# A change to a kernel

A Trainium2 kernel in raw Bass. Each change is traced through the code before it is run; then its result is given, and at the end why.

## The inputs

From the reference program:

~~~python
D_MODEL = 1024
BATCH = 1
SEQ = 512
DEPTH = 2
N_EVEN = (DEPTH + 1) // 2
N_ODD = DEPTH // 2
A_HEADS = 8
HEAD_DIM = 64
A_WIDTH = A_HEADS * HEAD_DIM
ATTN_BLOCK = 128
B_WIDTH = D_MODEL // 2
B_BLOCKS = 8
B_BLOCK_DIM = B_WIDTH // B_BLOCKS
CONV_WIDTH = 4
RG_C = 8.0
IN_AB = 3 * A_WIDTH + A_HEADS + 2 * B_WIDTH
C_WIDTH = 2 * D_MODEL
C_GROUPS = 8
C_GROUP_DIM = C_WIDTH // C_GROUPS
C_CHUNK = 128
MEM_LEN = 256
X_HEADS = 4
X_HEAD_DIM = D_MODEL // X_HEADS
N_GROUPS = 4
EXPERTS_PER_GROUP = 8
N_EXPERTS = N_GROUPS * EXPERTS_PER_GROUP
TOP_K = 2
D_EXPERT = D_MODEL // 2
EPS = 1e-6
kernel_name = "hybrid_fox_rglru_gmlp_hmoe"
~~~

The reference program's inputs, by name, type and shape:

~~~text
x: float32 [1, 512, 1024]
mem: float32 [1, 256, 1024]
norm_mix: float32 [2, 1024]
norm_cross: float32 [2, 1024]
norm_mem: float32 [2, 1024]
norm_ffn: float32 [2, 1024]
ab_w_in: float32 [1, 1024, 2568]
ab_f_bias: float32 [1, 8]
ab_q_gain: float32 [1, 64]
ab_k_gain: float32 [1, 64]
ab_conv_w: float32 [1, 4, 512]
ab_conv_b: float32 [1, 512]
ab_wa: float32 [1, 8, 64, 64]
ab_ba: float32 [1, 512]
ab_wx: float32 [1, 8, 64, 64]
ab_bx: float32 [1, 512]
ab_lambda: float32 [1, 512]
ab_w_out: float32 [1, 1024, 1024]
c_w_in: float32 [1, 1024, 4096]
c_b_in: float32 [1, 4096]
c_v_gain: float32 [1, 2048]
c_w_s: float32 [1, 8, 128, 128]
c_b_s: float32 [1, 8, 128]
c_w_out: float32 [1, 2048, 1024]
x_wq: float32 [2, 1024, 1024]
x_wkv: float32 [2, 1024, 2048]
x_wo: float32 [2, 1024, 1024]
x_q_gain: float32 [2, 256]
x_k_gain: float32 [2, 256]
moe_wg: float32 [2, 1024, 4]
moe_bg: float32 [2, 4]
moe_we: float32 [2, 1024, 32]
moe_be: float32 [2, 32]
moe_w_gate: float32 [2, 32, 1024, 512]
moe_w_up: float32 [2, 32, 1024, 512]
moe_w_down: float32 [2, 32, 512, 1024]
~~~

## The kernel

This version passes the check below. Parts that the changes do not touch are left out, as marked.

~~~python
from contextlib import ExitStack
import concourse.bass as bass
from concourse import mybir
F32 = mybir.dt.float32
F32R = mybir.dt.float32r
U32 = mybir.dt.uint32
I32 = mybir.dt.int32
ACT = mybir.ActivationFunctionType
ALU = mybir.AluOpType
AX = mybir.AxisListType
P = 128
D = 1024
KD = D // P
T = 512
TM = T // P
MEM = 256
MM = MEM // P
LAYERS = 2
EPS = 1e-6
A_HEADS, A_DIM = 8, 64
# ... lines 21 to 23 left out
X_HEADS, X_DIM = 4, 256
# ... lines 25 to 50 left out
STAGE = 3
# ... lines 52 to 54 left out
def dense_plan():
    plan, unit = {}, 0
    for layer in range(LAYERS):
        dense = ([("in", 10), ("out", 4)] if layer % 2 == 0 else [("cin", 16), ("cout", 8)])
        for name, units in dense + [("kv", 6), ("xq", 4), ("kv3", 2), ("xo", 4)]:
# ... lines 60 to 88 left out
def first_step(name, layer, c):
    return STEP0["kv3", layer] if (name, c) == ("kv", 3) else STEP0[name, layer] + steps_of(name) * c
def round_plan():
    names, half = [], {}
    for l in range(LAYERS):
# ... lines 94 to 110 left out
        names += [("kv", l, 0), ("ncross", l, 0), ("kv", l, 1), ("ncross", l, 1), ("kv", l, 2), ("ncross", l, 2), ("ncross", l, 3)]
        names += [("xq", l, 0), ("xkT", l, 0), ("xkT", l, 1), ("xq", l, 1)]
        names += [("kv", l, 3)]
        half.update({("nmix", l, m): l for m in range(TM)})
        half.update({("ncross", l, m): 0 if m == 1 else 1 for m in range(TM)})
        half.update({("kv", l, 0): 1, ("kv", l, 1): 0, ("kv", l, 2): 1, ("xkT", l, 0): 1, ("xkT", l, 1): 1})
        names += [("xo", l, c) for c in range(2)]
        half.update({("xq", l, 0): 0, ("xq", l, 1): 1, ("kv", l, 3): 0, ("xo", l, 0): 0, ("xo", l, 1): 1})
# ... lines 119 to 131 left out
DENSE = ("in", "out", "cin", "cout", "kv", "xq", "xo")
# ... lines 133 to 138 left out
GAIN_OF = {"in": "mix", "cin": "mix", "kv": "mem", "kv3": "mem", "xq": "cross"}
# ... lines 140 to 151 left out
def program(nc, A, out):
    ctx = ExitStack()
    with ctx:
# ... lines 155 to 161 left out
        def sb(name, shape, dt=F32, over=None, skip=0):
            if over is None:
# ... lines 164 to 174 left out
        split_buf = sb("split_buf", [P, 2 * STAGE * 512])
        wh = sb("wh", [P, STAGE, 512], F32R, over="split_buf")
        wl = sb("wl", [P, STAGE, 512], F32R, over="split_buf", skip=STAGE * 2048)
        slot6 = sb("slot6", [P, UNIT], over="split_buf")
        acts = sb("acts", [P, 8192])
        ah = sb("ah", [P, KD, T], F32R, over="acts")
        al = sb("al", [P, KD, T], F32R, over="acts", skip=16384)
# ... lines 182 to 186 left out
        before = sb("before", [P, P], F32R)
# ... lines 188 to 321 left out
        ps = ctx.enter_context(nc.psum_tensor("ps", [P, 8, 512], F32))
# ... lines 323 to 330 left out
        squares = sem("squares")
        norm_rstd = sem("norm_rstd")
        var_ready, rstd_ready = sem("var_ready"), sem("rstd_ready")
        hi_ready = sem("hi_ready")
        sq_ready, sq_used = sem("sq_ready"), sem("sq_used")
# ... lines 336 to 338 left out
        S = {n: sem(n) for n in (
# ... lines 340 to 342 left out
            "rows_clear c_rows fs_done fe_done fo_done fo_copied fo_ready fo_hi fo_lo q_turned q_out s_done mx_done p_done pn_done pt_done pt_copied o_done o_hi o_copied "
# ... lines 344 to 359 left out
        def dense_unit(name, l, u):
            if name == "cout":
                c, part = divmod(u, 4)
                return kcols(A["c_w_out"][0], 512 * c, 512)[:, 4 * part:4 * part + 4], 512
            c = u // 2
            w, col = {"in": (A["ab_w_in"][0], IN_COL[c % 5]),
                      "out": (A["ab_w_out"][0], 512 * c),
                      "cin": (A["c_w_in"][0], 512 * ((c + 4) % 8)),
                      "kv": (A["x_wkv"][l], 512 * c),
                      "kv3": (A["x_wkv"][l], 512 * 3),
                      "xq": (A["x_wq"][l], 512 * c),
                      "xo": (A["x_wo"][l], 512 * c)}[name]
# ... lines 372 to 390 left out
        def thin_view(part):
            return thin_w[:, 0:KD * 2 * ROUTES].rearrange("p (k n) -> p k n", n=2 * ROUTES)[:, :, part * ROUTES:(part + 1) * ROUTES]
# ... lines 393 to 432 left out
        def split_hi(act, pos, upto):
            for t in range(pos, upto):
                unit, s = unit_of_step(t)
                if t == 0:
                    act.wait_ge(S["gains_ready"], 1)
                g = gain_of_step(t)
                if s == 0:
                    act.wait_ge(ring_full[SLOT[unit]], 16 * NTH_LOAD[unit])
                after(act, w_used, t - STAGE + 1)
                act.activation(wh[:, t % STAGE, :], ring[:, SLOT[unit], 512 * s:512 * (s + 1)],
                               ACT.Copy, **({} if g is None else dict(scale=g))).then_inc(wh_ready, 1)
            return max(pos, upto)
        def split_lo(dve, pos, upto):
            for t in range(pos, upto):
# ... lines 447 to 449 left out
                if g is None:
                    dve.tensor_tensor(wl[:, t % STAGE, :], ring[:, SLOT[unit], 512 * s:512 * (s + 1)],
                                      wh[:, t % STAGE, :].bitcast(F32), ALU.subtract).then_inc(wl_ready, 1)
                else:
                    dve.scalar_tensor_tensor(out=wl[:, t % STAGE, :], in0=ring[:, SLOT[unit], 512 * s:512 * (s + 1)], scalar=g,
                                             in1=wh[:, t % STAGE, :].bitcast(F32), op0=ALU.mult, op1=ALU.subtract)\
                       .then_inc(wl_ready, 1)
            return max(pos, upto)
# ... lines 458 to 462 left out
        N_STEPS = _steps
        items_x = [(h, i) for h in range(X_HEADS) for i in range(TM)]
        N_ITEMS = len(items_x)
        SCORES, SCORE_BANK, PT_BANK, Q_BANK, O_BANK = 3, (2, 0, 1), (4, 7), (2, 3, 2, 3, 3, 3, 3, 3), 5
        FOX_PT = (pt0, pt1, pt2, pt3)
        FOX_UNITS = [(g, j) for g in range(A_PAIRS) for j in range(TM)]
        TOPS = [(g, tiles) for g in range(A_PAIRS) for tiles in ((3, 0), (2, 1))]
# ... lines 470 to 476 left out
        def _(sp):
            def free_slot(unit, l):
                user = USED_BY[unit]
                if user is not None:
# ... lines 481 to 487 left out
                elif SLOT[unit] == RING + 1:
                    sp.wait_ge(acc_done, PLAIN["nmem", l, MM - 1] + 1)
                    sp.wait_ge(squares, nats_upto("mem", l))
# ... lines 491 to 503 left out
            for (name, l), (u0, n) in PLAN.items():
# ... lines 505 to 518 left out
                with sp.If(n > SLOTS):
                    with sp.Fori(1, PASSES) as c:
                        with sp.If(n > c * SLOTS):
                            sp.wait_ge(stage_used, STAGES * PAIRS * (l + 1))
                            with sp.Fori(0, PAIRS) as e:
                                for part, k in enumerate((0, 10, 12)):
                                    sp.wait_ge(over_step[l], c * (OVER * PAIRS) + e * OVER + (1 - OVER * PAIRS + k))
                                    for j in range(4):
                                        src, cols = expert_unit(l, e, 4 * part + j)
# ... lines 528 to 537 left out
        def _(pe):
# ... lines 539 to 542 left out
            def dense(name, l, c, hi, lo, flip=False, rows=TM, ready=None, between={}, k0=0, lead=None):
# ... lines 544 to 546 left out
                def step(k, tiles):
                    for m in tiles:
                        for i, (w, a) in enumerate(((wh, hi), (wl, hi), (wh, lo))):
                            flags = dict(start=(k == 0 and i == 0), stop=(k == steps - 1 and i == 2))
                            if flip:
                                mm = pe.matmul(ps[:, b + m, 0:T], w[:, (t0 + k) % STAGE, m * P:(m + 1) * P],
                                               a[:, k, :], **flags)
                            else:
                                mm = pe.matmul(ps[:, b + m, :], a[:, (k + k0) % steps, m * P:(m + 1) * P],
                                               w[:, (t0 + k) % STAGE, :], **flags)
                    return mm
                if lead:
                    for m in range(rows):
                        for k in range(STAGE):
# ... lines 561 to 565 left out
                for k in range(STAGE if lead else 0, steps):
# ... lines 567 to 580 left out
            def norm_T(kind, l, tiles):
                for m in tiles:
# ... lines 583 to 606 left out
            def tile_ready(kind, l, turns):
                def wait(m, k):
                    if (m, k) in turns:
                        norm_T(kind, l, [turns[m, k]])
# ... lines 611 to 613 left out
            def thin_f(l):
                b = begin(("f", l, 0))
                pe.wait_ge(S["small_lo"], 1)
                for k in range(KD):
                    for i, (part, a) in enumerate(((0, ah), (1, ah), (0, al))):
                        c = (2 * k + part) * ROUTES
# ... lines 620 to 639 left out
            def routing(l):
                n = 2 * TM * l
                def products(c, low, tiles):
                    pe.wait_ge(S["xt_lo"] if low else S["xt_hi"], n + TM * c + tiles[1])
                    cols = slice(tiles[0] * P, tiles[1] * P)
                    for k in range(4 * c, 4 * c + 4):
                        mm = pe.matmul(ps[:, 3, cols], thin_w[:, 2 * k * ROUTES:2 * k * ROUTES + P], (ah, al)[low][:, k, cols],
                                       start=(k == 0 and not low), stop=(c == 1 and k == KD - 1 and low == 1 and tiles[1] == TM))
# ... lines 648 to 678 left out
            def fox(l):
# ... lines 680 to 695 left out
                def tops(r):
                    def run():
# ... lines 698 to 701 left out
                        g, tiles = TOPS[r]
                        for t, i in enumerate(tiles):
# ... lines 704 to 707 left out
                        for t, i in enumerate(tiles):
# ... lines 709 to 735 left out
                def values(u):
# ... lines 737 to 740 left out
                    for part in range(2):
                        for e in range(2):
                            h = 2 * g + e
                            mm = pe.matmul(ps[e * A_DIM:(e + 1) * A_DIM, fox_out(g) + part, j * P:T],
                                           (v0[:, j, h * A_DIM:(h + 1) * A_DIM], ones[:, 0:A_DIM].bitcast(F32))[part], fox_pt(g, e, j),
# ... lines 746 to 748 left out
                dense("in", l, 0, ah, al, lead=tile_ready("nmix", l, {(0, 1): 1, (0, 2): 2, (1, 1): 3}),
                      between={6: lambda: thin_f(l)})
                dense("in", l, 1, ah, al)
                dense("in", l, 2, ah, al, flip=True, between={5: c_turn, 6: lambda: heads_turn("qT", qn, 1)})
                heads_turn("kT", kn, 2)
                dense("in", l, 3, ah, al, between={3: tops(0), 5: tops(1), 6: tops(2), 7: tops(3)})
                dense("in", l, 4, ah, al, flip=True,
# ... lines 756 to 773 left out
                dense("out", l, 0, ah, al, k0=4,
                      ready=lambda k: pe.wait_ge(S["rec_lo"], k + 1) if k < 4 else pe.wait_ge(S["fo_lo"], k - 3))
                pe.wait_ge(S["fo_copied"], A_PAIRS)
                dense("out", l, 1, ah, al, k0=4, between={5: lambda: norm_T("nmem", l, range(MM))})
            def gmlp(l):
# ... lines 779 to 782 left out
                dense("cin", l, 0, ah, al, lead=tile_ready("nmix", l, {(1, 0): 2, (2, 0): 3}), between={6: row})
                for c in range(1, 4):
                    dense("cin", l, c, ah, al)
                for c in range(4, 7):
                    dense("cin", l, c, ah, al, flip=True)
# ... lines 788 to 803 left out
                dense("cin", l, 7, ah, al, flip=True, between={7: spatial(0)})
# ... lines 805 to 810 left out
            def cross(l):
                nc = lambda m: lambda: norm_T("ncross", l, [m])
                dense("kv", l, 0, mh, ml, rows=MM)
                dense("kv", l, 1, mh, ml, rows=MM, between={2: nc(0)})
                dense("kv", l, 2, mh, ml, rows=MM, between={2: nc(1), 6: nc(2)})
# ... lines 816 to 826 left out
                dense("xq", l, 0, ah, al, lead=tile_ready("ncross", l, {(1, 0): 3}), between={4: k_turn(0), 6: k_turn(1)})
                dense("xq", l, 1, ah, al)
                t0, h0, q0 = N_ITEMS * l, X_HEADS * l, KD * l
# ... lines 830 to 846 left out
                def transposes(n):
                    pe.wait_ge(S["pn_done"], t0 + n + 1)
                    if n >= 2:
                        pe.wait_ge(S["pt_copied"], t0 + n - 1)
                    for j in range(MM):
                        mm = pe.transpose(ps[:, PT_BANK[n % 2], j * P:(j + 1) * P], prob[:, n % 4, j * P:(j + 1) * P],
                                          ident[:, :])
                    mm.then_inc(S["pt_done"], 1)
# ... lines 855 to 861 stand in the diff
                                           xv[:, j, h * X_DIM + half * P:h * X_DIM + (half + 1) * P], ptX[h % 2][:, j, :],
                                           start=(j == 0), stop=(j == MM - 1))
                    mm.then_inc(S["o_done"], 1)
                def turns(*js):
                    def run():
                        for j in js:
                            turn(j)
                    return run
                dense("kv", l, 3, mh, ml, rows=MM, between={1: turns(0, 1), 5: turns(2, 3)})
                scores(0)
                half_taken(pe, ("xo", l, 0), 0)
                for n in range(1, SCORES):
                    scores(n)
                half_taken(pe, ("xo", l, 0), 1)
                for n in range(N_ITEMS):
                    if n + SCORES < N_ITEMS:
                        scores(n + SCORES)
                    if n + 1 < N_ITEMS:
                        transposes(n)
                    if n % 2 and n < 8:
                        turn(4 + n // 2)
# ... lines 883 to 889 stand in the diff
                def last_values():
                    values(X_HEADS - 1)
                    heads_out(1)()
                dense("xo", l, 0, ah, al, between={0: first, 1: lambda: transposes(N_ITEMS - 1), 2: last_values, 4: heads_out(2),
                                                   6: heads_out(3)})
                dense("xo", l, 1, ah, al, between={5: lambda: first_turns(l)})
            def gather(b, bank, block):
                for kk in range(2):
# ... lines 898 to 922 left out
            def hidden_in(bank, b, r, part, w):
                for k in range(4 * part, 4 * part + 4):
# ... lines 925 to 940 left out
            def down(part, w):
                for k in range(2 * part, 2 * part + 2):
# ... lines 943 to 948 left out
            def experts(l):
# ... lines 950 to 1017 left out
                def do_hidden(q, bank, part):
                    if bank == GATE:
                        pe.wait_ge(S["xg_ready"], 4 * (b0 + q // 2) + 2 * part + 2)
                        if part == 0:
                            after(pe, S["silu_done"], q0 + q)
                    elif part == 0:
                        after(pe, S["h_ready"], q0 + q)
                        pe.wait_ge(S["wcol_ready"], q0 + q + 1)
                    w = loaded(q, 2 * bank + part)
                    hidden_in(bank, q // 2, q % 2, part, w).then_inc(stage_used, 1)
                def do_down(q, part):
                    if part == 0:
                        pe.wait_ge(S["hT_ready"], q0 + q + 1)
                        after(pe, S["y_added"], 4 * (q0 + q) - 1)
                    down(part, loaded(q, 4 + part)).then_inc(stage_used, 1)
# ... lines 1033 to 1097 left out
                with pe.If(n > SLOTS):
                    pe.wait_ge(S["y_added"], TM * PAIRS * (l + 1))
                    with pe.Fori(1, PASSES) as c:
                        with pe.If(n > c * SLOTS):
                            with pe.Fori(0, PAIRS) as e:
                                at_ = lambda k: c * (OVER * PAIRS) + e * OVER + (1 - OVER * PAIRS + k)
                                def fetched(part):
                                    pe.wait_ge(over_full[l], c * (192 * PAIRS) + e * 192 + (64 * (part + 1) - 192 * PAIRS))
# ... lines 1106 to 1154 left out
        def _(act):
            pos = [0]
            links = [0]
            def link(ins):
                links[0] += 1
                ins.then_inc(achain, 1)
                act.wait_ge(achain, links[0])
            def split(key, c, between=None):
                first = first_step(*key, c)
                for s in sorted(between or {}):
# ... lines 1165 to 1172 stand in the diff
                nsq[0] += 1
                i = KINDS.index(kind)
                act.activation(throwaway[:, :], src[:, m, :], ACT.Square, scale=float(D) ** -0.5,
                               accum_out=mean[:, i, m:m + 1]).then_inc(squares, 1)
            def x_square(event, m):
                act.wait_ge(res_added, TM * event + m + 1)
                tile_square("cross", x, m, junk)
            def x_square_after_experts(l, m):
                act.wait_ge(S["y_added"], TM * (PAIRS * (l + 1) - 1) + m + 1)
                tile_square("mix", x, m, junk)
            def tile_hi(name, dst, m, kts, k0=0):
                b = round_done(act, name)
                src = ps[:, b:b + -(-kts // 4), :].rearrange("p a (k n) -> p (a k) n", n=P)
                act.activation(dst[:, k0:k0 + kts, m * P:(m + 1) * P], src, ACT.Copy).then_inc(hi_ready, 1)
            def norm(kind, l):
                tile_hi((kind, l, 0), ah, 0, KD)
                if l == 0:
                    split_next()
                for m in range(1, TM):
                    tile_hi((kind, l, m), ah, m, KD)
            def mem_squares(l):
                act.wait_ge(S["mem_loaded"], 16 * (l + 1))
                for m in range(MM):
                    tile_square("mem", mem, m, mem_junk if l % 2 == 0 else junk)
# ... lines 1197 to 1203 stand in the diff
                    sqs[0] += 1
            def copy_out(name, dst, tiles, kind):
                b = round_done(act, name)
                act.wait_ge(norm_rstd, nats_upto(kind, name[1]))
                for m in tiles:
                    kw = dict(scale=rnorm[:, KINDS.index(kind), m:m + 1])
                    ins = act.activation(dst(m), ps[:, b + m, :], ACT.Copy, **kw)
                    if m == tiles[-1] and m == (MM if name[0] == "kv" else TM) - 1:
                        ins.then_inc(took(name), 1)
            def fox(l, square):
                act.wait_ge(consts_ready, 2)
                act.wait_ge(S["f_scaled"], 1)
                act.activation(thin_view(0)[:, :, 0:A_HEADS], wsmall[:, :, 0:A_HEADS], ACT.Copy)\
                   .then_inc(S["small_hi"], 1)
                def squares0():
                    act.wait_ge(S["negc_ready"], 1)
                    head_squares(("in", l, 0), TM, A_DIM)
# ... lines 1221 to 1227 left out
                def c_keys():
                    b = round_done(act, ("cT", l, 0))
                    act.activation(ckey[:, :], ps[:, b, 0:TM * A_HEADS], ACT.Copy).then_inc(took(("cT", l, 0)), 1)
                def q_out():
                    b = round_done(act, ("qT", l, 0))
                    for dst in (qTr, qT):
                        for g in range(A_PAIRS):
                            ins = act.activation(dst[:, g, :], ps[:, b + g, :], ACT.Copy, scale=qg[:, :])
                    ins.then_inc(took(("qT", l, 0)), 1)
                    act.wait_ge(S["rows_clear"], 1)
                    act.activation(negcr[0:A_HEADS, :], negc[:, :], ACT.Copy).then_inc(S["c_rows"], 1)
                def k_copy():
                    b = round_done(act, ("kT", l, 0))
                    act.wait_ge(S["k_rounded"], 1)
                    for g in range(A_PAIRS):
                        ins = act.activation(kT[:, g, :], ps[:, b + g, :], ACT.Copy, scale=kg[:, :])
# ... lines 1244 to 1246 left out
                split(("in", l), 2, {3: lambda: head_squares(("in", l, 1), TM, A_DIM), 7: c_keys})
# ... lines 1248 to 1251 left out
                act.activation(negm[0:A_HEADS, :], ps[0:A_HEADS, b, :], ACT.Copy).then_inc(took(("mT", l, 0)), 1)
                split_next()
# ... lines 1254 to 1282 left out
                def output_hi(g):
                    act.wait_ge(S["fo_copied"], g + 1)
                    act.activation(ah[:, g, :], ov[:, g % 2, :], ACT.Copy).then_inc(S["fo_hi"], 1)
                def rec_his():
                    act.wait_ge(S["fo_done"], A_PAIRS - 1)
                    for m in range(4):
                        act.wait_ge(S["rec_ready"], m + 1)
                        act.activation(ah[:, 4 + m, :], gbT[:, m, :], ACT.Copy).then_inc(S["rec_hi"], 1)
                between = {0: decay(0), 1: decay(1), 2: decay(2), 3: decay(3), 6: roots, 8: lambda: output_hi(0),
                           12: lambda: output_hi(1), 14: rec_his}
# ... lines 1293 to 1296 left out
                output_hi(2)
                output_hi(3)
# ... lines 1299 to 1302 left out
            def gmlp(l, square):
# ... lines 1304 to 1320 left out
                split_next()
# ... lines 1322 to 1329 left out
                def gated_hi(*kts):
                    def run():
                        for kt in kts:
                            act.wait_ge(S["gt_ready"], kt + 1)
                            act.activation(gh[:, kt, :], gt[:, kt % 2, :], ACT.Copy).then_inc(S["gt_hi"], 1)
                    return run
                pos[0] = split_hi(act, pos[0], pos[0] + 2)
# ... lines 1337 to 1342 left out
            def cross(l):
                split(("kv", l), 0, {3 + m: (lambda m=m: x_square(2 * l, m)) for m in range(TM)})
                nc_hi = lambda m: lambda: tile_hi(("ncross", l, m), ah, m, KD)
                split(("kv", l), 1, {4: lambda: head_squares(("kv", l, 0), MM, X_DIM), 7: nc_hi(0)})
                split(("kv", l), 2, {4: lambda: head_squares(("kv", l, 1), MM, X_DIM), 7: nc_hi(1)})
                split_next()
                copy_out(("kv", l, 2), lambda m: xv[:, m, 0:512], range(MM), "mem")
                for m in range(2, TM):
                    tile_hi(("ncross", l, m), ah, m, KD)
                split(("xq", l), 0)
                split(("xq", l), 1, {3: lambda: head_squares(("xq", l, 0), TM, X_DIM)})
                t0, h0, q0 = N_ITEMS * l, X_HEADS * l, KD * l
                def turned(j):
                    act.wait_ge(S["q_turned"], q0 + j + 1)
                    act.activation(xqT[:, j, :], ps[:, Q_BANK[j], :], ACT.Copy, scale=xqg[:, l, j % 2:j % 2 + 1])\
                       .then_inc(S["q_out"], 1)
                def turns(*js):
                    def run():
# ... lines 1361 to 1372 stand in the diff
                        act.wait_ge(S["pt_done"], t0 + n - 3)
                    act.activation(prob[:, n % 4, :], ps[:, SCORE_BANK[n % SCORES], 0:MEM], ACT.Exp, bias=nmax[:, n:n + 1],
                                   accum_out=rsum[:, n:n + 1]).then_inc(S["p_done"], 1)
                def copies(n):
                    h, i = items_x[n]
                    act.wait_ge(S["pt_done"], t0 + n + 1)
                    if h >= 2:
                        act.wait_ge(S["o_done"], h0 + h - 1)
# ... lines 1381 to 1389 stand in the diff
                    if n + 2 < N_ITEMS:
                        exps(n + 2)
# ... lines 1392 to 1400 stand in the diff
                    after(act, S["half_squares"], n + TM * c + m)
                    act.activation(junk[:, 0:512], x[:, m, 512 * c:512 * (c + 1)], ACT.Square, scale=float(D) ** -0.5,
                                   accum_out=xms[:, c, m:m + 1]).then_inc(S["half_squares"], 1)
                def high(c, m):
                    act.wait_ge(S["xt_turned"], n + TM * c + m + 1)
                    bank = m if c == 0 else m % 3
                    act.activation(ah[:, 4 * c:4 * c + 4, m * P:(m + 1) * P],
                                   ps[:, bank, :].rearrange("p (k n) -> p k n", n=P), ACT.Copy).then_inc(S["xt_hi"], 1)
# ... lines 1409 to 1424 left out
            def xn_high(c, m):
                act.activation(half_row(xnh[:, m, :], c), half_by_row(x[:, m, :], c), ACT.Copy).then_inc(S["xn_hi"], 1)
            def small_hi(l):
                act.wait_ge(S["small_scaled"], l + 1)
                act.activation(thin_view(0), wsmall[:, :, :], ACT.Copy).then_inc(S["small_hi"], 1)
            def silu():
                return act.activation(sg[:, :], ps[:, GATE, :], ACT.Silu, scale=wcol[:, 1:2])
            def hidden_copy():
                return act.activation(hT[:, :, :], ps[:, TURN, :].rearrange("p (k n) -> p k n", n=P), ACT.Copy)
            def results_hi():
                return act.activation(yh[:, :], ps[:, Y:Y + 2, :].rearrange("p a n -> p (a n)"), ACT.Copy)
            def result_hi(half):
                return act.activation(yh[:, 512 * half:512 * (half + 1)], ps[:, Y + half, :], ACT.Copy)
            def experts(l):
# ... lines 1439 to 1445 left out
                def gathered(b, block, bank):
                    act.wait_ge(S["x_gathered"], 4 * (b0 + b) + block + 1)
                    for kk in range(2):
                        k = 2 * block + kk
                        ins = act.activation(xg[:, b % 2, k, :], ps[:, bank, kk * 256:(kk + 1) * 256], ACT.Copy,
                                             scale=grow[:, l, k:k + 1])
                    ins.then_inc(S["xg_ready"], 1)
                def pair(q):
# ... lines 1454 to 1459 left out
                    if q == 0 and l + 1 < LAYERS:
                        act.wait_ge(S["ws_turned"], 1)
                        act.activation(wsT[:, :, :], ps[:, MIX:MIX + 2, :].rearrange("p a (g n) -> p (a g) n", n=P),
                                       ACT.Copy).then_inc(S["wsT_ready"], 1)
# ... lines 1464 to 1469 left out
                    if q + 1 == PAIRS:
                        if l + 1 < LAYERS:
                            act.wait_ge(stage_used, STAGES * (q0 + q) + 4)
                            split_next()
# ... lines 1474 to 1490 left out
                with act.If(n > SLOTS):
                    with act.Fori(1, PASSES) as c:
                        with act.If(n > c * SLOTS):
                            with act.Fori(0, PAIRS) as e:
                                at_ = lambda k: c * (OVER * PAIRS) + e * OVER + (1 - OVER * PAIRS + k)
                                act.wait_ge(over_step[l], at_(4))
                                for k in range(KD):
                                    ins = act.activation(xg[:, 0, k, 0:P], ps[:, MIX + k // 4, k % 4 * P:(k % 4 + 1) * P],
                                                         ACT.Copy, scale=grow[:, l, k:k + 1])
# ... lines 1500 to 1530 left out
        def _(dve):
            pos = [0]
# ... lines 1533 to 1537 left out
            def split(key, c, between=None):
                first = first_step(*key, c)
                for s in sorted(between or {}):
                    pos[0] = split_lo(dve, pos[0], first + s)
                    between[s]()
                pos[0] = split_lo(dve, pos[0], first + steps_of(key[0]))
            def split_next():
                pos[0] = split_lo(dve, pos[0], min(pos[0] + STAGE, N_STEPS))
            rstds, sqs = [0], [0]
            def norm(kind, l):
# ... lines 1548 to 1551 left out
                for m in range(TM):
                    tile_lo((kind, l, m), ah, al, m, KD)
                    if (m, l) == (0, 0):
                        split_next()
            his = [0]
            def tile_lo(name, hi, lo, m, kts):
                his[0] += 1
                dve.wait_ge(hi_ready, his[0])
                b = first_bank(name)
                src = ps[:, b:b + -(-kts // 4), :].rearrange("p a (k n) -> p (a k) n", n=P)
# ... lines 1562 to 1575 stand in the diff
                b = 4 * HALF[name]
                for m in range(tiles):
                    ins = dve.tensor_tensor(dst(m).rearrange("p (h d) -> p h d", d=dim),
                                            ps[:, b + m, :].rearrange("p (h d) -> p h d", d=dim),
                                            rstd[:, m * nh:(m + 1) * nh].unsqueeze(2).to_broadcast([P, nh, dim]), ALU.mult)
                ins.then_inc(took(name), 1)
                wait_taken(dve, name)
                dve.engine_nop().then_inc(heads_ready, 1)
            def residual(name, cols, last):
# ... lines 1585 to 1591 left out
                if last:
                    dve.engine_nop().then_inc(took(name), 1)
                else:
                    ins.then_inc(took(name), 1)
            def fox(l):
# ... lines 1597 to 1600 left out
                dve.tensor_tensor(thin_view(1)[:, :, 0:A_HEADS], wsmall[:, :, 0:A_HEADS],
                                  thin_view(0)[:, :, 0:A_HEADS].bitcast(F32), ALU.subtract).then_inc(S["small_lo"], 1)
# ... lines 1603 to 1606 left out
                link(dve.tensor_scalar(xqg[:, :, :], xqg[:, :, :], float(X_DIM) ** -0.5, None, ALU.mult))
                args = (TM, A_HEADS, A_DIM)
# ... lines 1609 to 1621 left out
                def f_sums():
                    dve.wait_ge(S["f_ln"], 2)
                    link(dve.tensor_tensor(zf[:, :], zf[:, :], ef[:, :], ALU.subtract))
                    dve.tensor_tensor_scan(negc[:, :], onecol[0:A_HEADS, :].to_broadcast([A_HEADS, T]), zf[:, :], 0.0,
                                           ALU.mult, ALU.subtract).then_inc(S["negc_ready"], 1)
                    link(dve.tensor_tensor(spl[:, :], lam2[:, :], spl[:, :], ALU.subtract))
# ... lines 1628 to 1631 left out
                def k_taken():
                    dve.wait_ge(S["k_copied"], 1)
                    dve.engine_nop().then_inc(took(("kT", l, 0)), 1)
# ... lines 1635 to 1640 left out
                def maxima(r):
                    g, tiles = TOPS[r]
                    b = round_done(dve, ("top", l, r))
                    for t, i in enumerate(tiles):
# ... lines 1645 to 1665 left out
                split(("in", l), 1, {1: f_inputs, 3: both(f_sums, lambda: head_means(("in", l, 0), *args)),
                                     6: lambda: head_scales(("in", l, 0), *args, lambda m: qn[:, m, :])})
                split(("in", l), 2, {3: lambda: head_means(("in", l, 1), *args),
                                     6: lambda: head_scales(("in", l, 1), *args, lambda m: kn[:, m, :])})
# ... lines 1670 to 1678 left out
                dve.engine_nop().then_inc(took(("in", l, 4)), 1)
                split_next()
# ... lines 1681 to 1715 left out
                def output_lo(g):
                    dve.wait_ge(S["fo_copied"], g + 1)
                    dve.wait_ge(S["fo_hi"], g + 1)
                    dve.tensor_tensor(al[:, g, :], ov[:, g % 2, :], ah[:, g, :].bitcast(F32),
                                      ALU.subtract).then_inc(S["fo_lo"], 1)
# ... lines 1721 to 1728 left out
                output_lo(0)
                output(1)
                output_lo(1)
                output(2)
                for m in range(4):
                    dve.wait_ge(S["rec_hi"], m + 1)
                    dve.tensor_tensor(al[:, 4 + m, :], gbT[:, m, :], ah[:, 4 + m, :].bitcast(F32),
                                      ALU.subtract).then_inc(S["rec_lo"], 1)
                output_lo(2)
                output(3)
                output_lo(3)
# ... lines 1740 to 1743 left out
            def gmlp(l):
                def v_part(c, m):
                    def run():
# ... lines 1747 to 1756 left out
                        if m == TM - 1:
                            dve.wait_ge(S["v_pre"], n + 1)
                            dve.engine_nop().then_inc(took(("cin", l, c)), 1)
# ... lines 1760 to 1766 left out
                split_next()
# ... lines 1768 to 1772 left out
                dve.tensor_scalar(ss[:, 0:TM], rinv[:, 0:TM], 1.0 / C_W, None, ALU.mult).then_inc(var_ready, 1)
# ... lines 1774 to 1779 left out
                def u_scale(c, m):
                    def run():
# ... lines 1782 to 1784 left out
                        if m == 3:
                            dve.wait_ge(S["u_scaled"], n + 1)
                            dve.engine_nop().then_inc(took(("cin", l, c)), 1)
# ... lines 1788 to 1798 left out
                pos[0] = split_lo(dve, pos[0], pos[0] + 2)
                dve.wait_ge(S["bs_loaded"], 16)
                dve.wait_ge(squares, nats_upto("mem", l))
                def gated(*kts):
                    def run():
                        for kt in kts:
# ... lines 1805 to 1813 left out
                            if kt == 15:
                                dve.engine_nop().then_inc(took(("mix", l, 0)), 1)
# ... lines 1816 to 1826 left out
            def cross(l):
                last = ("out", l, 1, 512) if l % 2 == 0 else ("cout", l, 1, 512)
                args = (MM, 2, X_DIM)
                xkh = lambda c: lambda: head_scales(("kv", l, c), *args, lambda m: xkn[:, m, 512 * c:512 * (c + 1)])
                split(("kv", l), 0, {3: lambda: residual(last[:3], last[3], True)})
                nc_lo = lambda m: lambda: tile_lo(("ncross", l, m), ah, al, m, KD)
                split(("kv", l), 1, {4: lambda: head_means(("kv", l, 0), *args), 6: xkh(0), 8: nc_lo(0)})
                split(("kv", l), 2, {4: lambda: head_means(("kv", l, 1), *args), 6: xkh(1), 8: nc_lo(1)})
                split_next()
                wait_taken(dve, ("kv", l, 2))
# ... lines 1837 to 1839 left out
                    def run():
                        b = round_done(dve, ("xkT", l, r))
                        for j in range(4):
                            ins = dve.tensor_scalar(xkT[:, 4 * r + j, :], ps[:, b + j, 0:MEM], xkg[:, l, j % 2:j % 2 + 1],
                                                    None, ALU.mult)
                        ins.then_inc(took(("xkT", l, r)), 1)
                    return run
                args = (TM, 2, X_DIM)
# ... lines 1848 to 1854 stand in the diff
                    dve.wait_ge(S["s_done"], t0 + n + 1)
                    dve.tensor_reduce(nmax[:, n:n + 1], ps[:, SCORE_BANK[n % SCORES], 0:MEM], AX.X, ALU.max, negate=True)\
                       .then_inc(S["mx_done"], 1)
                def normalise(n):
                    dve.wait_ge(S["p_done"], t0 + n + 1)
# ... lines 1860 to 1878 stand in the diff
                                      gcol[:, l, :].unsqueeze(2).to_broadcast([P, KD, ROUTES]), ALU.mult)\
                       .then_inc(S["small_scaled"], 1)
                def half_added():
                    b = round_done(dve, ("xo", l, 0))
                    for m in range(TM):
                        dve.tensor_tensor(x[:, m, 0:512], ps[:, b + m, :], x[:, m, 0:512], ALU.add).then_inc(S["x_half"], 1)
                    dve.engine_nop().then_inc(took(("xo", l, 0)), 1)
                def low(c, m):
                    dve.wait_ge(S["xt_hi"], 2 * TM * l + TM * c + m + 1)
                    bank = m if c == 0 else m % 3
                    dve.tensor_tensor(al[:, 4 * c:4 * c + 4, m * P:(m + 1) * P],
                                      ps[:, bank, :].rearrange("p (k n) -> p k n", n=P),
                                      ah[:, 4 * c:4 * c + 4, m * P:(m + 1) * P].bitcast(F32), ALU.subtract)\
                       .then_inc(S["xt_lo"], 1)
                split(("xo", l), 1, {2: small_scale, 3: half_added, 6: lambda: small_lo(l)})
# ... lines 1894 to 1897 left out
                b = round_done(dve, ("xo", l, 1))
# ... lines 1899 to 1902 left out
                dve.engine_nop().then_inc(took(("xo", l, 1)), 1)
# ... lines 1904 to 1909 left out
            def small_lo(l):
                dve.wait_ge(S["small_hi"], l + 2)
                dve.tensor_tensor(thin_view(1), wsmall[:, :, :], thin_view(0).bitcast(F32), ALU.subtract)\
                   .then_inc(S["small_lo"], 1)
            def route(l):
# ... lines 1915 to 1926 left out
                link(dve.scalar_tensor_tensor(out=gcode[:, :, :], in0=gbest[:, :, :], scalar=float(2 * GROUPS),
                                              in1=ids[:, 0:GROUPS].unsqueeze(1).to_broadcast(four),
                                              op0=ALU.mult, op1=ALU.subtract))
                link(dve.tensor_reduce(gtop[:, :], gcode[:, :, :], AX.X, ALU.max))
                link(dve.tensor_tensor(goff[:, :, :], gtop[:, :].unsqueeze(2).to_broadcast(four), gcode[:, :, :], ALU.subtract))
# ... lines 1932 to 1946 left out
                dve.tensor_tensor(ge[:, :, :], lg[:, :, 0:GROUPS], gmax[:, :].unsqueeze(2).to_broadcast(four),
                                  ALU.subtract).then_inc(S["g_sub"], 1)
                dve.tensor_tensor(ed[:, :, :], em8[:, :, 1:2], em8[:, :, 0:1], ALU.subtract).then_inc(S["e_sub"], 1)
# ... lines 1950 to 1964 left out
            def slot_table(l):
# ... lines 1966 to 1972 left out
                dve.tensor_tensor(tabw[:, :, :, 1], tab[:, :, :, 1], tabw[:, :, :, 0].bitcast(F32), ALU.subtract)
                dve.tensor_tensor(tabw[:, :, :, 3], each, tabw[:, :, :, 2].bitcast(F32), ALU.subtract)\
                   .then_inc(S["tabw_ready"], 1)
            def most_slots(l):
# ... lines 1977 to 1979 left out
                dve.engine_nop().then_inc(took(("total", l, 0)), 1)
                dve.engine_nop().then_inc(over_step[l], 1)
                dve.engine_nop().then_inc(S["tab_ready"], 1)
# ... lines 1983 to 1992 left out
            def results_lo():
                return dve.tensor_tensor(yl[:, :], ps[:, Y:Y + 2, :].rearrange("p a n -> p (a n)"), yh[:, :].bitcast(F32),
                                         ALU.subtract)
            def result_lo(half):
                part = slice(512 * half, 512 * (half + 1))
                return dve.tensor_tensor(yl[:, part], ps[:, Y + half, :], yh[:, part].bitcast(F32), ALU.subtract)
# ... lines 1999 to 2001 left out
            def xn_lo(l, c, m):
                dve.wait_ge(S["xn_hi"], 2 * TM * l + TM * c + m + 1)
                dve.tensor_tensor(half_row(xnl[:, m, :], c), half_by_row(x[:, m, :], c), half_row(xnh[:, m, :], c).bitcast(F32),
                                  ALU.subtract).then_inc(S["xn_lo"], 1)
            def experts(l):
# ... lines 2007 to 2039 left out
                def pair(q):
# ... lines 2041 to 2052 left out
                    if q + 1 == PAIRS and l + 1 < LAYERS:
                        dve.wait_ge(stage_used, STAGES * (q0 + q) + 4)
                        split_next()
# ... lines 2056 to 2113 left out
        def _(pool):
# ... lines 2115 to 2124 left out
            pool.engine_nop().then_inc(consts_ready, 1)
            powers, nsq = [0], [0]
            def xn_low(l, c, m):
                pool.wait_ge(S["xn_hi"], 2 * TM * l + TM * c + m + 1)
                pool.tensor_tensor(half_row(xnl[:, m, :], c), half_by_row(x[:, m, :], c), half_row(xnh[:, m, :], c).bitcast(F32),
                                   ALU.subtract).then_inc(S["xn_low"], 1)
            def power(n, kind=None, tiles=1):
                powers[0] += 1
                pool.wait_ge(var_ready, powers[0])
                if kind is None:
                    link(pool.tensor_scalar(rstd[:, 0:n], ss[:, 0:n], EPS, None, ALU.add))
                else:
                    by_tile = lambda v: v[:, 0:n].rearrange("p (m h) -> p m h", m=tiles)
                    eps = epsn[:, KINDS.index(kind), 0:tiles].unsqueeze(2).to_broadcast([P, tiles, n // tiles])
                    link(pool.tensor_tensor(by_tile(rstd), by_tile(ss), eps, ALU.add))
                pool.tensor_tensor(rstd[:, 0:n], rstd[:, 0:n], halfp[:, 0:n], ALU.pow).then_inc(rstd_ready, 1)
            def norm_power(kind, tiles):
                i = KINDS.index(kind)
                for m in range(tiles):
                    nsq[0] += 1
                    pool.wait_ge(squares, nsq[0])
# ... lines 2146 to 2148 left out
                link(pool.tensor_scalar(epsn[:, i, 0:tiles], vnorm[:, i, 0:tiles], EPS, None, ALU.mult))
            def constants():
# ... lines 2151 to 2162 left out
                pool.engine_nop().then_inc(consts_ready, 1)
# ... lines 2164 to 2168 left out
            for l in range(LAYERS):
# ... lines 2170 to 2191 left out
                norm_power("mem", MM)
                if l % 2:
                    for kt in range(16):
                        pool.wait_ge(S["gt_hi"], kt + 1)
                        pool.tensor_tensor(gl[:, kt, :], gt[:, kt % 2, :], gh[:, kt, :].bitcast(F32),
                                           ALU.subtract).then_inc(S["gt_lo"], 1)
                norm_power("cross", TM)
                power(2 * MM, "mem", MM)
# ... lines 2200 to 2206 stand in the diff
                    .then_inc(S[f"small_loaded{l + 1}"], 16)
                pool.wait_ge(S["half_squares"], 2 * TM * l + TM)
                link(pool.tensor_scalar(xms[:, 0, :], xms[:, 0, :], EPS, None, ALU.add))
                for m in range(2, TM):
                    xn_low(l, 0, m)
                for m in range(TM):
                    pool.wait_ge(S["half_squares"], 2 * TM * l + TM + m + 1)
                    link(pool.tensor_tensor(xrs[:, m:m + 1], xms[:, 0, m:m + 1], xms[:, 1, m:m + 1], ALU.add))
# ... lines 2215 to 2262 left out
~~~

## The check

Each version is built for the chip and then run in the instruction-level simulator with its race detector on. The run must end, and the outputs must be finite and agree with the reference within bounds. A version can fail by a data race, a semaphore race, a deadlock, NaN or inf, wrong values, a read of memory that it has not written, or a refusal by the build. The simulator fills memory that was never written with NaN and refuses most reads of bytes that still belong to an earlier tile.

## Change 1, to the kernel above

~~~diff
--- before.py
+++ after.py
@@ -855,7 +855,7 @@
                 def values(h):
                     pe.wait_ge(S["pt_copied"], t0 + TM * (h + 1))
                     if h:
-                        pe.wait_ge(S["o_copied"], h0 + h)
+                        pe.wait_ge(S["o_copied"], 2 * (h0 + h))
                     for half in range(2):
                         for j in range(MM):
                             mm = pe.matmul(ps[:, O_BANK + half, :],
@@ -883,7 +883,7 @@
                     if n % TM == 0 and n:
                         values(n // TM - 1)
                 def heads_out(h):
-                    return lambda: pe.wait_ge(S["o_copied"], h0 + h + 1)
+                    return lambda: pe.wait_ge(S["o_copied"], 2 * (h0 + h + 1))
                 def first():
                     pe.wait_ge(S["p_done"], t0 + N_ITEMS)
                     heads_out(0)()
@@ -1165,8 +1165,8 @@
                     pos[0] = split_hi(act, pos[0], first + s)
                     between[s]()
                 pos[0] = split_hi(act, pos[0], first + steps_of(key[0]))
-            def split_next():
-                pos[0] = split_hi(act, pos[0], min(pos[0] + STAGE, N_STEPS))
+            def split_next(n=STAGE):
+                pos[0] = split_hi(act, pos[0], min(pos[0] + n, N_STEPS))
             nsq = [0]
             def tile_square(kind, src, m, throwaway):
                 after(act, squares, nsq[0])
@@ -1197,7 +1197,7 @@
             sqs = [0]
             def head_squares(name, tiles, dim):
                 b = round_done(act, name)
-                for m in range(tiles):
+                for m in (range(tiles) if type(tiles) is int else tiles):
                     after(act, sq_used, sqs[0] - 1)
                     act.activation(sq[:, sqs[0] % 2, :], ps[:, b + m, :], ACT.Square,
                                    scale=float(dim) ** -0.5).then_inc(sq_ready, 1)
@@ -1361,12 +1361,11 @@
                         for j in js:
                             turned(j)
                     return run
-                def squares_and_turns():
-                    head_squares(("xq", l, 1), TM, X_DIM)
-                    turns(0, 1)()
-                split(("kv", l), 3, {3: squares_and_turns, 7: turns(2, 3)})
-                split_next()
+                squares = lambda *ms: lambda: head_squares(("xq", l, 1), ms, X_DIM)
+                split(("kv", l), 3, {3: squares(0, 1), 4: squares(2, 3), 5: turns(0, 1), 7: turns(2, 3)})
+                split_next(STAGE - 1)
                 copy_out(("kv", l, 3), lambda m: xv[:, m, 512:1024], range(MM), "mem")
+                split_next(1)
                 def exps(n):
                     act.wait_ge(S["mx_done"], t0 + n + 1)
                     if n >= 4:
@@ -1381,9 +1380,12 @@
                     act.activation(ptX[h % 2][:, :, i * P:(i + 1) * P],
                                    ps[:, PT_BANK[n % 2], 0:MEM].rearrange("p (j n) -> p j n", n=P),
                                    ACT.Copy).then_inc(S["pt_copied"], 1)
-                def output_hi(h):
+                def output_hi(h, part):
                     act.wait_ge(S["o_done"], h0 + h + 1)
-                    act.activation(ah[:, 2 * h:2 * h + 2, :], ps[:, O_BANK:O_BANK + 2, :], ACT.Copy).then_inc(S["o_hi"], 1)
+                    act.activation(ah[:, 2 * h + part, :], ps[:, O_BANK + part, :], ACT.Copy).then_inc(S["o_hi"], 1)
+                def last_hi():
+                    for part in range(2):
+                        output_hi(X_HEADS - 1, part)
                 for n in range(2):
                     exps(n)
                 for n in range(N_ITEMS):
@@ -1392,9 +1394,9 @@
                     copies(n)
                     if n % 2 and n < 8:
                         turned(4 + n // 2)
-                    if n % TM == 1 and n > 1:
-                        output_hi(n // TM - 1)
-                split(("xo", l), 0, {4: lambda: output_hi(X_HEADS - 1)})
+                    if n % TM in (1, 2) and n > 2:
+                        output_hi(n // TM - 1, n % TM - 1)
+                split(("xo", l), 0, {4: last_hi})
                 split(("xo", l), 1, {4: lambda: small_hi(l)})
                 n = 2 * TM * l
                 def square(c, m):
@@ -1562,14 +1564,15 @@
                 dve.tensor_tensor(lo[:, 0:kts, m * P:(m + 1) * P], src,
                                   hi[:, 0:kts, m * P:(m + 1) * P].bitcast(F32), ALU.subtract).then_inc(took(name), 1)
             def head_means(name, tiles, nh, dim):
-                for m in range(tiles):
+                for m in (range(tiles) if type(tiles) is int else tiles):
                     dve.wait_ge(sq_ready, sqs[0] + 1)
                     sqs[0] += 1
                     dve.tensor_reduce(ss[:, m * nh:(m + 1) * nh],
                                       sq[:, (sqs[0] - 1) % 2, :].rearrange("p (h d) -> p h d", d=dim), AX.X, ALU.add)\
                        .then_inc(sq_used, 1)
-                dve.wait_ge(sq_used, sqs[0])
-                dve.engine_nop().then_inc(var_ready, 1)
+                if type(tiles) is int or tiles[-1] == TM - 1:
+                    dve.wait_ge(sq_used, sqs[0])
+                    dve.engine_nop().then_inc(var_ready, 1)
             def head_scales(name, tiles, nh, dim, dst):
                 rstds[0] += 1
                 dve.wait_ge(rstd_ready, rstds[0])
@@ -1848,7 +1851,8 @@
                 xqh = lambda c: lambda: head_scales(("xq", l, c), *args, lambda m: xqn[:, m, 512 * c:512 * (c + 1)])
                 split(("xq", l), 0, {6: k_out(0), 8: k_out(1)})
                 split(("xq", l), 1, {3: lambda: head_means(("xq", l, 0), *args), 5: xqh(0)})
-                split(("kv", l), 3, {3: lambda: head_means(("xq", l, 1), *args), 7: xqh(1)})
+                means = lambda *ms: lambda: head_means(("xq", l, 1), ms, 2, X_DIM)
+                split(("kv", l), 3, {3: means(0, 1), 4: means(2, 3), 7: xqh(1)})
                 split_next()
                 t0, h0 = N_ITEMS * l, X_HEADS * l
                 def maxima(n):
@@ -1860,19 +1864,22 @@
                     link(dve.reciprocal(rinv[:, n:n + 1], rsum[:, n:n + 1]))
                     dve.tensor_scalar(prob[:, n % 4, :], prob[:, n % 4, :], rinv[:, n:n + 1], None,
                                       ALU.mult).then_inc(S["pn_done"], 1)
-                def output_lo(h):
-                    dve.wait_ge(S["o_hi"], h0 + h + 1)
-                    dve.tensor_tensor(al[:, 2 * h:2 * h + 2, :], ps[:, O_BANK:O_BANK + 2, :],
-                                      ah[:, 2 * h:2 * h + 2, :].bitcast(F32), ALU.subtract).then_inc(S["o_copied"], 1)
+                def output_lo(h, part):
+                    dve.wait_ge(S["o_hi"], 2 * (h0 + h) + part + 1)
+                    dve.tensor_tensor(al[:, 2 * h + part, :], ps[:, O_BANK + part, :],
+                                      ah[:, 2 * h + part, :].bitcast(F32), ALU.subtract).then_inc(S["o_copied"], 1)
+                def last_lo():
+                    for part in range(2):
+                        output_lo(X_HEADS - 1, part)
                 for n in range(SCORES):
                     maxima(n)
                 for n in range(N_ITEMS):
                     normalise(n)
                     if n + SCORES < N_ITEMS:
                         maxima(n + SCORES)
-                    if n % TM == 2 and n > 2:
-                        output_lo(n // TM - 1)
-                split(("xo", l), 0, {4: lambda: output_lo(X_HEADS - 1)})
+                    if n % TM >= 2 and n > TM:
+                        output_lo(n // TM - 1, n % TM - 2)
+                split(("xo", l), 0, {4: last_lo})
                 def small_scale():
                     dve.wait_ge(S[f"small_loaded{l + 1}"], 32)
                     dve.tensor_tensor(wsmall[:, :, :], wsmall[:, :, :],
@@ -2200,7 +2207,7 @@
                 power(2 * MM, "mem", MM)
                 power(2 * TM, "cross", TM)
                 power(2 * TM, "cross", TM)
-                pool.wait_ge(S["o_copied"], X_HEADS * (l + 1))
+                pool.wait_ge(S["o_copied"], 2 * X_HEADS * (l + 1))
                 pool.dma_start(wsmall[:, :, 0:GROUPS], A["moe_wg"][l].rearrange("(k p) n -> p k n", p=P))\
                     .then_inc(S[f"small_loaded{l + 1}"], 16)
                 pool.dma_start(wsmall[:, :, GROUPS:36], A["moe_we"][l].rearrange("(k p) n -> p k n", p=P))\
~~~

### Trace

1. The hunks, in order.
- PE `values` and `heads_out`: `o_copied` targets are doubled.
- ACT `split_next(n=STAGE)`: the count becomes a parameter.
- ACT `head_squares` takes an int or a tuple of tiles, touching `sq`, `sq_ready`, `sq_used` and xq banks 4 to 7.
- ACT `cross`: the squares of `("xq", l, 1)` run at 3 and 4, the turns at 5 and 7. The xo presplit becomes two steps, `copy_out`, one step.
- ACT `output_hi(h, part)`: one bank of 5 and 6 per call, two `o_hi` increments per head. `last_hi` does both parts.
- DVE `head_means` takes tuples and signals `var_ready` only after tile 3. The calls move to 3 and 4.
- DVE `output_lo(h, part)`: two `o_copied` increments per head. `last_lo` does both.
- Pool: the `o_copied` target before the `wsmall` load is doubled.

2. Does the new local `squares = lambda *ms: ...` capture a use of the semaphore `squares`? Python makes the name local to the whole of ACT's `cross`. The printed uses of the semaphore are in `tile_square`, a separate function that resolves it from the enclosing scope. In the printed part of `cross`, calls before the assignment go to `x_square`, `head_squares`, `copy_out` and `tile_hi`, none naming `squares` directly in that body. Lines 1409 to 1424 are left out, and nothing printed points to a use there.

3. Tuple tiles. `head_squares(("xq", l, 1), ms, X_DIM)` with ms = (0, 1) reads banks 4 and 5; with (2, 3) it reads banks 6 and 7. `sqs[0]` continues across both calls. Let q be its value at tile 0. Tile 2 waits `sq_used` for q+1, so tile 0's `sq` slot has been reduced before it is overwritten; tile 3 likewise waits for tile 1. DVE writes `ss[:, 0:4]` in the first call and `ss[:, 4:8]` in the second. Condition `tiles[-1] == TM - 1` is 1 == 3, false, then 3 == 3, true. There is one `var_ready` per group, which pool's `powers` count expects, after `wait_ge(sq_used, sqs[0])`, which covers all four reductions. Calls with `TM` or `MM` take the int branch. The body of `round_done` is left out; its printed uses wait and return a bank, and calling it twice with one name adds no increment.

4. Can the split squares stall? Let f be the first kv3 step.
- ACT: steps f to f+2, squares 0 and 1, step f+3, squares 2 and 3, step f+4, turns 0 and 1, steps f+5 and f+6, turns 2 and 3, step f+7.
- DVE: steps f to f+2, means 0 and 1, step f+3, means 2 and 3, then on to f+6 and `xqh(1)`.

DVE's means 0 need only squares 0. ACT's square 2 needs means 0, whose DVE predecessors are steps up to f+2, already split by ACT. DVE's step f+3 needs ACT's f+3, which lies behind squares 0 and 1 only. No cycle forms.

5. Do the later turns on ACT block PE? PE has `between={1: turns(0, 1), 5: turns(2, 3)}`, on banks 2, 3, 2, 3. ACT reaches `turned(0)` after step f+4, whose ring wait needs step f+1 consumed. PE's turns 0 and 1 use separate banks, and the xqn half they need comes from `xqh(0)` in the preceding xq split. PE can therefore pass them and consume f+1. PE's turns 2 and 3 sit around step f+5 and need `q_out` for turns 0 and 1, which ACT gives before splitting f+5. ACT's turns at 7 need f+6 split, hence f+3 consumed, which PE does before its entry at 5. Both sides advance.

6. The presplit of xo, with g its first step. ACT now does g, g+1, `copy_out`, g+2. DVE's `split_next()` still does three, so its third waits for ACT's `copy_out`. That copy waits for kv3 to finish on PE and for `norm_rstd`. Every kv3 step is already split by both engines, so kv3 ends without DVE's later work. Step g+2 itself waits for g-1, the last kv3 step. Position ends at g+3 on both engines, so `split(("xo", l), 0, {4: ...})` resumes equally.

7. Output counts. PE issues values(0), (1), (2) at n = 4, 8, 12, and values(3) in xo.
- ACT: `n % TM in (1, 2) and n > 2` gives n = 5, 6, 9, 10, 13, 14, with heads 0, 0, 1, 1, 2, 2 and parts 0, 1 alternating.
- DVE: `n % TM >= 2 and n > TM` gives n = 6, 7, 10, 11, 14, 15 with the same heads and parts.

With `last_hi` and `last_lo` each layer has 8 increments. In layer 0, head 0 part 0 waits `o_hi` 1 and part 1 waits 2; head 3 waits 7 and 8. In layer 1, h0 = 4, so head 0 part 0 waits 9. `values(h)` waits 2(h0+h): 2, 4, 6, all increments of the preceding heads. `heads_out(3)` waits 8 and pool waits 8, then 16. Each semaphore's printed increments come from one engine, so no other increment can meet a wait early.

8. Deadlock over the shifted outputs, middle trip. DVE at n = 7 runs normalise(7), maxima(10), then waits `o_hi` 2.
- ACT gives that at n = 6 after exps(8), copies(6) and its own part 0.
- exps(8) needs maxima(8), done by DVE at n = 5. copies(6) needs transposes(6), hence normalise(6), done before DVE's first output.
- PE at n = 8 runs scores(11), transposes(8), values(1). transposes(8) needs normalise(8), which DVE reaches after `o_copied` 2.
- ACT's output at n = 9 needs values(1). Before it, copies(8) waits `o_done` 1, long met.

Head 2 is the same: DVE at n = 15 waits `o_hi` 6, given by ACT at n = 14 after transposes(14), needing normalise(14).

9. The tail. PE's `first` needs `p_done` 16 and `o_copied` 2. Step g runs, then transposes(15). values(3) needs copies(15) on ACT and `o_copied` 6, given by DVE at n = 15. ACT then splits g+3, which needs only g consumed, and runs `last_hi` on `o_done` 4. PE after values(3) waits 4, already met, so steps g+2 and g+3 proceed. Step g+4 is split after `last_hi`, whose input PE has already issued. `heads_out(2)` needs 6 and `heads_out(3)` needs 8, both reachable.

10. PSUM and operands. ACT may read bank 6 for part 1 while DVE reads bank 5 for part 0. The Trainium skill's PSUM page says collisions are per bank and quadrant, so different banks are safe. DVE reads a bank only after the matching `o_hi`, which is attached to ACT's read of it. PE overwrites banks 5 and 6 only after both `o_copied` increments. The squares read banks 4 to 7 while PE writes 0 to 3, and DVE's `xqh(1)` reads 4 to 7 only after `rstd_ready`. `ah[:, 2 * h + part, :]` is [P, 512], matching one bank; DVE has one PSUM input and one SBUF input.

11. Reuse of `ah` and `al`: the first write, at n = 5, waits for `o_done`, incremented by a PE matmul behind the xq matmuls that read those rows. The skill's TensorE page states that matmuls complete in program order, so those reads are over.

12. Weighing. No printed wait lacks its increment, and no count disagrees. The residual risk is an unseen use of `o_hi`, `o_copied` or the name `squares`, or unseen state in `round_done`. The riskiest new access is DVE's part 0 read during ACT's part 1 read; the two read different banks, and `dve.wait_ge(S["o_hi"], 2 * (h0 + h) + part + 1)` puts each DVE read after ACT's read of the same bank. The forecast is a pass.

Verdict before the run: it passes the check (chance of passing: 90 in 100).

### Result

The version passed the check. It also gave the right result on a Trainium2 chip.

## Why change 1 passed

A near version deadlocked:

~~~text
DeadlockException: Deadlock detected!
simulate(): machine quiescent with 47 timeline(s) still parked — deadlock:
  core 0 I-11529: parked on SemWait { wait: SyncWait { sync_type: semaphore, id: 129, ant_name: Some("sq_used"), wait_mode: sem_ge_imm, wait_value: Some(17), wait_reg: None }, receive_overhead_ns: 8 }
  core 0 I-13712: parked on SemWait { wait: SyncWait { sync_type: semaphore, id: 110, ant_name: Some("wh_ready"), wait_mode: sem_ge_imm, wait_value: Some(100), wait_reg: None }, receive_overhead_ns: 7 }
[cut]
~~~

From that version to this one:

~~~diff
--- before.py
+++ after.py
@@ -1363,5 +1363,5 @@
                     return run
                 squares = lambda *ms: lambda: head_squares(("xq", l, 1), ms, X_DIM)
-                split(("kv", l), 3, {2: squares(0, 1), 3: squares(2, 3), 4: turns(0), 5: turns(1), 7: turns(2, 3)})
+                split(("kv", l), 3, {3: squares(0, 1), 4: squares(2, 3), 5: turns(0, 1), 7: turns(2, 3)})
                 split_next(STAGE - 1)
                 copy_out(("kv", l, 3), lambda m: xv[:, m, 512:1024], range(MM), "mem")
@@ -1565,5 +1565,5 @@
                                   hi[:, 0:kts, m * P:(m + 1) * P].bitcast(F32), ALU.subtract).then_inc(took(name), 1)
             def head_means(name, tiles, nh, dim):
-                for m in range(tiles):
+                for m in (range(tiles) if type(tiles) is int else tiles):
                     dve.wait_ge(sq_ready, sqs[0] + 1)
                     sqs[0] += 1
@@ -1571,6 +1571,7 @@
                                       sq[:, (sqs[0] - 1) % 2, :].rearrange("p (h d) -> p h d", d=dim), AX.X, ALU.add)\
                        .then_inc(sq_used, 1)
-                dve.wait_ge(sq_used, sqs[0])
-                dve.engine_nop().then_inc(var_ready, 1)
+                if type(tiles) is int or tiles[-1] == TM - 1:
+                    dve.wait_ge(sq_used, sqs[0])
+                    dve.engine_nop().then_inc(var_ready, 1)
             def head_scales(name, tiles, nh, dim, dst):
                 rstds[0] += 1
@@ -1851,5 +1852,6 @@
                 split(("xq", l), 0, {6: k_out(0), 8: k_out(1)})
                 split(("xq", l), 1, {3: lambda: head_means(("xq", l, 0), *args), 5: xqh(0)})
-                split(("kv", l), 3, {4: lambda: head_means(("xq", l, 1), *args), 7: xqh(1)})
+                means = lambda *ms: lambda: head_means(("xq", l, 1), ms, 2, X_DIM)
+                split(("kv", l), 3, {3: means(0, 1), 4: means(2, 3), 7: xqh(1)})
                 split_next()
                 t0, h0 = N_ITEMS * l, X_HEADS * l
~~~

The place most easily broken is the interleaving of `head_squares` and `head_means` inside kv3's split. `sq` has two slots, so ACT's third square must wait until DVE has reduced the first. DVE reaches that reduction only after its `wl` steps, each of which needs ACT's `wh` step. The rule, from the code: DVE's mean of tile 0 must not lie behind a split step that ACT issues after square 2.

Here f is 96 (24 units of four steps come before kv3) and 16 squares precede. The new version has `{3: squares(0, 1), 4: squares(2, 3), ...}` on ACT and `{3: means(0, 1), 4: means(2, 3), 7: xqh(1)}` on DVE. Square 2 waits for `sq_used` 17, and DVE posts it after step 98, before its step 99. ACT has split both before it reaches square 2.

The near version had `3: squares(2, 3)` on ACT and one `head_means` at 4 on DVE. ACT stopped at `sq_used` 17 before splitting step 99. DVE needed step 99's `wh`, count 100, before any mean. The message shows exactly 17 and 100. It names no engines, but among the printed waits only ACT's at square 2 asks `sq_used` for 17. The 100 fits DVE's `split_lo` at step 99, whose wait lines are left out. Moving either side by one step would suffice in the code; not run.

The trace in hindsight. The forecast was right. Step 4 decided it: square 2 needs mean 0, whose predecessors on DVE end at f+2, and step f+3 lies behind squares 0 and 1 only. Step 3's count, `sq_used` for q+1, is the near version's 17 with q = 16.

One sentence is false: step 2 puts the printed uses of the semaphore `squares` in `tile_square`, but `sp`, `dve` and `pool` also wait on it. None of those is in ACT's `cross`, so step 2's answer holds. Steps 2 and 3 admit unseen lines, among them the body of `round_done`. Steps 5 and 9 rest without saying so on left-out code for PE's `turn` and for where `between` fires in `dense`. The pass settles for the checked run the open doubts about the name `squares`, the doubled `o_copied` counts and the repeated `round_done`.

To carry over. When work on a two-slot buffer is moved between paired split streams on two engines, find for the first slot-reuse wait the last split step before its release on the consumer, and check that the producer issues that step before the wait.
